# A change to a kernel

A Trainium2 kernel in raw Bass for eight cores. Each change is traced through the code before it is run; then its result is given, and at the end why.

## The inputs

From the reference program:

~~~python
D_MODEL = 1024
BATCH = 1
SEQ = 512
DEPTH = 1
MEM_LEN = 256
MLA_HEADS = 8
MLA_Q_RANK = 256
MLA_KV_RANK = 128
MLA_NOPE = 64
MLA_ROPE = 32
MLA_V = 64
ROPE_THETA = 10000.0
SB_HEADS = 8
SB_HEAD_DIM = 64
X_HEADS = 4
X_HEAD_DIM = 128
D_FF = -(-8 * D_MODEL // (3 * 256)) * 256
Q_BLOCK = 128
EPS = 1e-6
SB_WIDTH = SB_HEADS * SB_HEAD_DIM
IN_SPLITS = (MLA_Q_RANK, MLA_KV_RANK, MLA_ROPE, SB_WIDTH, SB_WIDTH, SB_WIDTH, D_MODEL, D_MODEL)
D_IN = MLA_Q_RANK + MLA_KV_RANK + MLA_ROPE + 3 * SB_WIDTH + 2 * D_MODEL
kernel_name = "hybrid_mla_stickbreaking_gated_block"
_drawn_inputs = setup_inputs
def setup_inputs(seed: int = 0) -> dict:
    key = jax.random.key(seed)
    ks = jax.random.split(key, 24)
    def w(k, shape, fan_in):
        return jax.random.normal(k, shape, jnp.float32) * (fan_in ** -0.5)
    def gain(k, shape):
        return 1.0 + 0.01 * jax.random.normal(k, shape, jnp.float32)
    L = DEPTH
    return {
        "x": jax.random.normal(ks[0], (BATCH, SEQ, D_MODEL), jnp.float32),
        "mem": jax.random.normal(ks[1], (BATCH, MEM_LEN, D_MODEL), jnp.float32),
        "positions": jnp.broadcast_to(jnp.arange(SEQ, dtype=jnp.int32)[None, :], (BATCH, SEQ)),
        "g_mix": gain(ks[2], (L, D_MODEL)),
        "w_in": w(ks[3], (L, D_MODEL, D_IN), D_MODEL),
        "b_gate": 0.01 * jax.random.normal(ks[4], (L, 2, D_MODEL), jnp.float32),
        "g_q_lat": gain(ks[5], (L, MLA_Q_RANK)),
        "w_uq": w(ks[6], (L, MLA_Q_RANK, MLA_HEADS * (MLA_NOPE + MLA_ROPE)), MLA_Q_RANK),
        "g_kv_lat": gain(ks[7], (L, MLA_KV_RANK)),
        "w_ukv": w(ks[8], (L, MLA_KV_RANK, MLA_HEADS * (MLA_NOPE + MLA_V)), MLA_KV_RANK),
        "w_a_proj": w(ks[9], (L, MLA_HEADS * MLA_V, D_MODEL), MLA_HEADS * MLA_V),
        "w_b_proj": w(ks[10], (L, SB_WIDTH, D_MODEL), SB_WIDTH),
        "w_o": w(ks[11], (L, D_MODEL, D_MODEL), D_MODEL),
        "g_x": gain(ks[12], (L, D_MODEL)),
        "g_mem": gain(ks[13], (L, D_MODEL)),
        "w_xq": w(ks[14], (L, D_MODEL, X_HEADS * X_HEAD_DIM), D_MODEL),
        "w_xkv": w(ks[15], (L, D_MODEL, 2 * X_HEADS * X_HEAD_DIM), D_MODEL),
        "w_xo": w(ks[16], (L, X_HEADS * X_HEAD_DIM, D_MODEL), X_HEADS * X_HEAD_DIM),
        "g_ffn": gain(ks[17], (L, D_MODEL)),
        "w_gate": w(ks[18], (L, D_MODEL, D_FF), D_MODEL),
        "w_up": w(ks[19], (L, D_MODEL, D_FF), D_MODEL),
        "w_down": w(ks[20], (L, D_FF, D_MODEL), D_FF),
        "g_final": gain(ks[21], (D_MODEL,)),
    }
def setup_inputs(seed=0):
    import zlib
    import numpy as np
    out = dict(_drawn_inputs(seed))
    spreads = {}
    factors = {'g_mix': 8.0,
     'b_gate': 8.0,
     'g_q_lat': 8.0,
     'g_kv_lat': 8.0,
     'g_x': 8.0,
     'g_mem': 8.0,
     'g_ffn': 8.0,
     'g_final': 5.482}
    for name, (base, spread) in spreads.items():
        noise = np.random.default_rng([zlib.crc32(name.encode()), seed]).standard_normal(out[name].shape)
        drawn = base * np.exp(spread * noise) if base else spread * noise
        out[name] = __import__('jax').numpy.asarray(drawn.astype(out[name].dtype))
    for name, factor in factors.items():
        out[name] = (out[name] * factor).astype(out[name].dtype)
    return out
~~~

## The kernel

This version passes the check below. Parts that the changes do not touch are left out, as marked.

~~~python
from contextlib import ExitStack
import concourse.bass as bass
import numpy as np
from concourse import mybir
from concourse.alu_op_type import AluOpType as ALU
F32 = mybir.dt.float32
F32R = mybir.dt.float32r
I32 = mybir.dt.int32
ACT = mybir.ActivationFunctionType
AX_X = mybir.AxisListType.X
CORES = 8
P = 128
S = 512
OWN = S // CORES
D = 1024
KD = D // P
NT = S // P
MEM = 256
NH, NOPE, ROPE, DV = 8, 64, 32, 64
QK = NOPE + ROPE
QR, KVR = 256, 128
SBD = 64
PAIRS = NH // 2
XH, XD = 4, 128
# ... lines 25 to 34 left out
KB = 1024
C_CQ, C_CKV, C_SBQ = 0, QR, QR + KVR + ROPE
C_SBK, C_SBV = C_SBQ + 512, C_SBQ + 1024
# ... lines 38 to 45 stand in the diff
         + [("xo", 2048)] * 2 + [("ffn", 2048)] * 22 + [("down", 2048)] * 11)
(U_CQ, U_SBK1, U_VB, U_SBQ, U_UQ, U_SBK2, U_XK, U_XV, U_A, U_B, U_XK2, U_WO, U_XQ, U_XV2, U_XO, U_F, U_DN, U_END) = (
    2, 3, 4, 6, 8, 13, 18, 19, 20, 22, 24, 25, 29, 31, 32, 34, 56, 67)
U_G = (9, 14)
OFFS = [0]
for _name, _cols in UNITS:
# ... lines 52 to 58 stand in the diff
HI_SLOT = (0, 1, 0, 1, 0, 0, 0, 0, 0, 0)
RING, S_X, S_M, S_H, S_SCORES, S_EARLY, S_MORE, S_HIGH, SLOTS = 7, 7, 8, 9, 10, 12, 14, 18, 19
CYCLE = [2, 14, 15, 16, 17, 3, 4, 5, 6, 10, 11, 12, 13, 0, 1]
# ... lines 62 to 68 stand in the diff
        def sb_at(name, shape, dt, off):
            size = int(np.prod(shape[1:])) * 4
            assert off + size <= 229344, (name, off, size)
            return nc.alloc_sbuf_tensor_at(name, shape, dt, offset=off)
        def sb(name, shape, dt=F32):
            off = at[0]
            at[0] += (int(np.prod(shape[1:])) * 4 + 31) // 32 * 32
            return sb_at(name, shape, dt, off)
# ... lines 77 to 80 left out
        def sem(name):
# ... lines 82 to 86 left out
        ident, ones = sb("ident", [P, P]), sb("ones", [P, P])
# ... lines 88 to 91 left out
        rs_own, rs_q, rs_x, rs_xs, rs_f = (sb(n, [P, 1]) for n in ("rs_own", "rs_q", "rs_x", "rs_xs", "rs_f"))
        rs_tok, rs_z, ss_c, rs_c = (sb(n, [P, NT]) for n in ("rs_tok", "rs_z", "ss_c", "rs_c"))
        stat = sb("stat", [P, 16])
        stat_x = sb("stat_x", [P, 16])
        key_rel = sb("key_rel", [P, NT])
        xo_t = sb("xo_t", [P, KD, OWN])
# ... lines 98 to 104 stand in the diff
        sq = sb("sq", [P, KD, OWN])
        gain_row = sb_at("gain_row", [P, S], F32, slot_x + 6 * KB)
        y_t = sb_at("y_t", [P, S], F32, at[0])
        h_own = sb("h_own", [P, KD, OWN])
# ... lines 109 to 115 stand in the diff
        act_row = [sb("act_row0", [P, S])]
        spare_rows = [slot_m, slot_m + 2 * KB] + [at[0] + 2 * KB * n for n in range(4)]
        act_row.append(sb("act_row1", [P, S]))
        dve_row = [sb(f"dve_row{n}", [P, S]) for n in range(3)]
        sp_hi = [sb_at(f"sp_hi{n}", [P, S], F32R, off) for n, off in enumerate(spare_rows[:4])]
        after_hi = [sb_at(f"after_hi{n}", [P, S], F32R, off) for n, off in enumerate(spare_rows[4:])]
        rope_tmp = sb("rope_tmp", [P, 256])
        c0 = at[0]
        mask_mla = sb("mask_mla", [P, S])
        c_raw = sb("c_raw", [P, NT, KVR + ROPE])
        kr_tmp, kr_one, kr = sb("kr_tmp", [P, NT, ROPE]), sb("kr_one", [P, NT, ROPE]), sb("kr", [P, NT, PAIRS, ROPE])
        cn_t, kr_t, q_abs = (sb(n, [P, S]) for n in ("cn_t", "kr_t", "q_abs"))
        q_rope = sb("q_rope", [P, 2, OWN])
        q_diag = sb("q_diag", [P, PAIRS, P])
        at[0] = max(at[0], c0 + 16 * KB)
# ... lines 131 to 138 left out
        probs, p_t, stick, sp = (sb_at(n, [P, NT, S], F32, a0 + 8 * KB * i) for i, n in enumerate(("probs", "p_t", "stick", "sp")))
        sp_after = [sb_at(f"sp_after{n}", [P, S], F32, a0 + 8 * KB + 2 * KB * n) for n in range(2)]
        sp_lo = sb_at("sp_lo", [P, NT, S], F32R, a0 + 24 * KB)
        after_lo = [sb_at(f"after_lo{n}", [P, S], F32R, a0 + 8 * KB + 2 * KB * n) for n in range(2)]
        o_lat = sb_at("o_lat", [P, S], F32, a0 + 12 * KB)
        xk, xv = sb_at("xk", [P, XH, MEM], F32, a0), sb_at("xv", [P, 2, S], F32, a0 + 4 * KB)
# ... lines 145 to 150 stand in the diff
        f_t = sb_at("f_t", [P, FF // P, OWN], F32, h0 + 8 * KB)
        f_s = [sb_at(f"f_s{n}", [P, 4, OWN], F32, h0 + 14 * KB + KB * n) for n in range(2)]
        mem_t, mem_lo = sb_at("mem_t", [P, KD, MEM], F32, at[0]), sb("mem_lo", [P, KD, MEM], F32R)
        rs_mem = sb("rs_mem", [P, MEM])
        xq_t = sb_at("xq_t", [P, XH, OWN], F32, at[0])
        mem_sq = sb("mem_sq", [P, MEM])
        xout_t = sb_at("xout_t", [P, XH, OWN], F32, at[0])
# ... lines 158 to 169 left out
        ps = [ctx.enter_context(nc.psum_tensor(f"ps{b}", [P, S], F32)) for b in range(8)]
        raw_in = [sem(f"raw_in{s}") for s in range(SLOTS)]
        x_in = [sem(f"x_in{c}") for c in range(len(X_CHUNKS))]
        va_in = [[sem(f"va_in{s}{p}") for p in range(len(V_PIECES[s]) - 1)] for s in range(2)]
        warm_ok, last_in = sem("warm_ok"), sem("last_in")
        small_in, xo_in, ukv_in, mem_in, y_out = map(sem, ("small_in", "xo_in", "ukv_in", "mem_in", "y_out"))
        pool_const, masks_ok, zero_ok, memsq_ok, pool_step = map(sem, ("pool_const", "masks_ok", "zero_ok", "memsq_ok", "pool_step"))
        dve_step, act_step = sem("dve_step"), sem("act_step")
        unit_done, stat_mm, rs_ok = sem("unit_done"), sem("stat_mm"), sem("rs_ok")
        hi_ok, lo_ok, sq_sum_ok = sem("hi_ok"), sem("lo_ok"), sem("sq_sum_ok")
        trig_arg, trig_ok = sem("trig_arg"), sem("trig_ok")
        h_own_ok, sq_own_ok, x_sum_ok, x_sq_ok, h_hi_ok, h_ok = map(sem, ("h_own_ok", "sq_own_ok", "x_sum_ok", "x_sq_ok", "h_hi_ok", "h_ok"))
        c_raw_ok, sbv_a_ok, sbv_b_ok, cn_ok, kr_ok, rs_z_ok = map(sem, ("c_raw_ok", "sbv_a_ok", "sbv_b_ok", "cn_ok", "kr_ok", "rs_z_ok"))
        cq_row_ok, cq_mm, cq_sum_ok, cq_t_ok, sq_q_ok = map(sem, ("cq_row_ok", "cq_mm", "cq_sum_ok", "cq_t_ok", "sq_q_ok"))
        qn_row_ok, rope_row_ok, nope_mm, rope_mm, q_diag_ok, q_rope_ok = map(
            sem, ("qn_row_ok", "rope_row_ok", "nope_mm", "rope_mm", "q_diag_ok", "q_rope_ok"))
        kt_mm, cn_t_ok, kr_t_ok, sbk_mm, sbk_ok, q_abs_mm, q_abs_ok = map(
            sem, ("kt_mm", "cn_t_ok", "kr_t_ok", "sbk_mm", "sbk_ok", "q_abs_mm", "q_abs_ok"))
        sbq_row_ok, sbq_mm, sbq_ok = map(sem, ("sbq_row_ok", "sbq_mm", "sbq_ok"))
# ... lines 189 to 195 stand in the diff
        tri_ok, sp_hi_ok, sp_lo_ok, after_hi_ok, after_lo_ok = map(sem, ("tri_ok", "sp_hi_ok", "sp_lo_ok", "after_hi_ok", "after_lo_ok"))
        row_ok, comb_mm = sem("row_ok"), sem("comb_mm")
        left_mm = sem("left_mm")
        m_a_ok, m_ok, x2_ok, h_x_ok, sq2_ok = map(sem, ("m_a_ok", "m_ok", "x2_ok", "h_x_ok", "sq2_ok"))
        xq_row_ok, xq_mm, xq_ok, xs_mm, xmax_ok, xe_ok, xp_ok, xt_mm, xp_t_ok, xpv_mm, xout_ok = map(
            sem, ("xq_row_ok", "xq_mm", "xq_ok", "xs_mm", "xmax_ok", "xe_ok", "xp_ok", "xt_mm", "xp_t_ok", "xpv_mm", "xout_ok"))
        x3_ok, h_f_ok, sq3_ok = map(sem, ("x3_ok", "h_f_ok", "sq3_ok"))
        f_row_ok, f_mm, f_exp_ok, f_ok = map(sem, ("f_row_ok", "f_mm", "f_exp_ok", "f_ok"))
        sides_ok, gain_ok, gain_mm, gain_row_ok = map(sem, ("sides_ok", "gain_ok", "gain_mm", "gain_row_ok"))
        sq4_ok, end_mm, y_ok = map(sem, ("sq4_ok", "end_mm", "y_ok"))
        def fl(ap):
            return ap.bitcast(F32)
        def cut(b, n, a=0):
            return ps[b][:, a:a + n * OWN].rearrange("p (k n) -> p k n", k=n)
# ... lines 210 to 215 left out
        def gain(row, n):
            return par[:, row:row + n].unsqueeze(2).to_broadcast([P, n, OWN])
        def tok(t):
            return slice(t * P, (t + 1) * P)
        class Steps:
            def __init__(self, eng, s):
                self.eng, self.sem, self.n = eng, s, 0
            def link(self, ins):
                ins.then_inc(self.sem, 1)
                self.n += 1
                self.eng.wait_ge(self.sem, self.n)
# ... lines 227 to 232 left out
        def _(sp_q):
            def unit(u):
                if SLOT[u] in SLOT[:u]:
                    sp_q.wait_ge(unit_done, max(v for v in range(u) if SLOT[v] == SLOT[u]) + 1)
                elif SLOT[u] == S_HIGH:
                    sp_q.wait_ge(unit_done, U_VB + 1)
# ... lines 239 to 281 left out
        def _(pe):
# ... lines 283 to 286 left out
            def by_depth(u, acts, bank, n, k_first=0, kts=4, start=True, stop=True):
                arrived(pe, u)
                w = w_raw[SLOT[u]]
                for kk in range(kts):
                    half = slice(kk % 2 * OWN, (kk % 2 + 1) * OWN)
# ... lines 292 to 316 left out
            def two_units(u, acts, ready, banks, k_first, start, between):
                pe.wait_ge(*ready(0))
                quarter(u, acts, banks[0], k_first, 0, start, False)
                pe.wait_ge(*ready(1))
                quarter(u + 1, acts, banks[0], k_first + 2, 0, False, True).then_inc(left_mm, 1)
                quarter(u, acts, banks[1], k_first, 1, start, False).then_inc(unit_done, 1)
                between()
                quarter(u + 1, acts, banks[1], k_first + 2, 1, False, True).then_inc(unit_done, 1)
# ... lines 325 to 335 left out
            def flip(bank, row, n):
                for k in range(n):
                    last = pe.transpose(ps[bank][:, tok(k)], row[:, tok(k)], ident[:, :])
                return last
            def values(s, first):
# ... lines 341 to 352 left out
                last.then_inc(unit_done, 1)
            def ones_products(n):
                for _ in range(n):
# ... lines 356 to 361 stand in the diff
            pe.wait_ge(x_sum_ok, 1)
            for t in range(NT):
                last = pe.matmul(ps[7][:, t:t + 1], x_sq[:, 0, tok(t)], ones[:, 0:1], start=True, stop=True)
            last.then_inc(stat_mm, 1)
            def sb_keys(s, m, bank):
# ... lines 367 to 372 left out
                last.then_inc(unit_done if m else sbk_mm, 1)
# ... lines 374 to 380 left out
            flip(7, act_row[0], 2).then_inc(cq_mm, 1)
# ... lines 382 to 388 left out
            def mem_keys(s, bank, first=0, steps=2 * KD):
# ... lines 390 to 396 left out
                if first + steps == 2 * KD:
                    last.then_inc(unit_done, 1)
            def mem_values(s, bank, first=0, steps=2 * KD):
# ... lines 400 to 407 left out
                if first + steps == 2 * KD:
                    last.then_inc(unit_done, 1)
# ... lines 410 to 413 left out
            for k in range(2):
                half = slice(k * OWN, (k + 1) * OWN)
# ... lines 416 to 419 left out
            last.then_inc(unit_done, 1)
# ... lines 421 to 431 left out
            flip(7, act_row[1], 4).then_inc(nope_mm, 1)
# ... lines 433 to 439 left out
            last.then_inc(q_abs_mm, 1)
            pe.wait_ge(rope_row_ok, 1)
            flip(6, dve_row[0], 2).then_inc(rope_mm, 1)
# ... lines 443 to 451 stand in the diff
            pe.wait_ge(sbv_b_ok, 4)
            sb_keys(5, 1, 3)
            pe.wait_ge(q_abs_ok, 1)
# ... lines 455 to 463 left out
            for i in range(PAIRS):
                r = slice(i * ROPE, (i + 1) * ROPE)
                pe.matmul(ps[i][:, :], q_rope[r, :, :], kr_t[r, :], start=False, stop=True).then_inc(s_mm, 1)
            pe.wait_ge(mem_lo_ok, 1)
            mem_keys(6, 6)
            pe.wait_ge(p_ok, PAIRS)
            for t in range(NT):
# ... lines 471 to 484 stand in the diff
                last.then_inc(z_mm, 1)
            pe.wait_ge(o_lat_ok, 1)
# ... lines 487 to 493 stand in the diff
            by_columns(U_A + 1, oa_t, 4, 2, False, True)
            def add_product(t, w, hi, lo):
                pe.matmul(ps[t][:, :], w[:, :], hi, start=False, stop=True, skip_group_check=True)
                return pe.matmul(ps[t][:, :], w[:, :], lo, start=False, stop=True, skip_group_check=True)
            pe.wait_ge(tri_ok, 2)
            for n, t in enumerate((3, 2, 1, 0)):
# ... lines 500 to 506 left out
                last.then_inc(w_mm, 1)
            def flip_part(n, i, bank):
                pe.wait_ge(row_ok, 2 * n + i - 1)
                for k in range(2):
                    last = pe.transpose(ps[bank][:, tok(k)], act_row[0][:, tok(2 * i + k)], ident[:, :])
                last.then_inc(comb_mm, 1)
# ... lines 513 to 518 left out
                                     start=n == 0 and i % 2 == 0, stop=True, skip_group_check=True)
                return last
            pe.wait_ge(a_ok, 1)
# ... lines 522 to 549 stand in the diff
            row_sums(7, 2)
            mem_values(9, 3, 3, 2)
            pe.wait_ge(xq_row_ok, 1)
            flip(6, act_row[1], 2).then_inc(xq_mm, 1)
# ... lines 554 to 567 left out
            for g, bank in enumerate((1, 4)):
                pe.wait_ge(xv_ok, g + 1)
                for h in (2 * g, 2 * g + 1):
                    for j in range(2):
# ... lines 572 to 578 stand in the diff
                    pe.wait_ge(f_ok, b - 1)
                flip(3 + b % 2, act_row[b % 2], FN[b] // P).then_inc(f_mm, 1)
            for b in range(NFB):
                kts = 1024 // FN[b]
                for j in range(KD // kts):
# ... lines 584 to 590 stand in the diff
                        turn(b - 1)
                    if b == 1 and j == 1:
                        pe.wait_ge(x3_ok, 2)
# ... lines 594 to 605 left out
            for j in range(U_END - U_DN - 2):
# ... lines 607 to 615 left out
                last.then_inc(unit_done, 1)
            pe.wait_ge(f_ok, NFB)
            arrived(pe, U_END - 2)
            for part, u in enumerate((U_END - 2, U_END - 1)):
# ... lines 620 to 626 left out
                last.then_inc(unit_done, 1)
# ... lines 628 to 633 left out
        def _(act):
            steps = Steps(act, act_step)
            def inv_rms(dst, src, size):
                steps.link(act.activation(dst, src, ACT.Ln, scale=1.0 / size, bias=eps_c[0:dst.shape[0], :]))
                act.activation(dst, dst, ACT.Exp, scale=-0.5).then_inc(rs_ok, 1)
# ... lines 639 to 641 left out
            def split_hi(s, piece=0):
# ... lines 643 to 647 left out
                if HI_SLOT[s] in HI_SLOT[:s]:
                    act.wait_ge(unit_done, max(SPLIT[n] for n in range(s) if HI_SLOT[n] == HI_SLOT[s]) + 1)
                c = UNITS[u][1] // PIECES[s]
# ... lines 651 to 656 stand in the diff
            act.activation(ones_r[:, :], neg_ones[:, :], ACT.Copy).then_inc(tri_ok, 1)
            act.wait_ge(small_in, 16)
            for k in range(KD):
                act.wait_ge(x_in[X_CHUNK[k]], 16)
                act.activation(h_hi[:, k, :], x_t[:, k, :], ACT.Copy, scale=par[:, R_MIX + k:R_MIX + k + 1]).then_inc(h_hi_ok, 1)
                if k:
                    act.activation(x_sq[:, k, :], x_t[:, k, :], ACT.Square).then_inc(x_sq_ok, 1)
# ... lines 664 to 670 stand in the diff
            inv_rms(rs_tok[:, :], ps[7][:, 0:NT], D)
            act.wait_ge(unit_done, 2)
            for t in range(NT):
                act.wait_ge(c_raw_ok, t + 1)
                act.activation(sbv[:, t, 0:VREST], ps[t][:, KVR + ROPE:VC], ACT.Copy, scale=rs_tok[:, t:t + 1]).then_inc(sbv_a_ok, 1)
# ... lines 676 to 679 left out
            act.activation(sbk[:, 0, :], ps[4][:, :], ACT.Copy).then_inc(sbk_ok, 1)
# ... lines 681 to 683 left out
            act.wait_ge(unit_done, U_CQ + 1)
            act.activation(act_row[0][:, 0:QR], ps[7][:, 0:QR], ACT.Copy, scale=rs_own[:, :]).then_inc(cq_row_ok, 1)
            act.wait_ge(unit_done, U_SBK1 + 1)
            act.activation(sbk[:, 1, :], ps[5][:, :], ACT.Copy).then_inc(sbk_ok, 1)
# ... lines 688 to 690 left out
            act.activation(cos_t[:, :, :], turns[:, :, :], ACT.Sin, bias=half_pi_c).then_inc(trig_ok, 1)
# ... lines 692 to 696 left out
            def rest_out(t):
                act.activation(sbv[:, t, VREST:S], ps[t][:, 0:VC], ACT.Copy, scale=rs_tok[:, t:t + 1]).then_inc(sbv_b_ok, 1)
            act.wait_ge(unit_done, U_VB + 2)
            for t in range(NT):
                rest_out(t)
            act.wait_ge(unit_done, U_UQ + 1)
            act.activation(act_row[1][:, :], ps[5][:, :], ACT.Copy, scale=rs_q[:, :]).then_inc(qn_row_ok, 1)
            act.wait_ge(kt_mm, 1)
            act.activation(cn_t[:, :], ps[0][:, :], ACT.Copy, scale=par[:, R_KV:R_KV + 1]).then_inc(cn_t_ok, 1)
# ... lines 706 to 713 stand in the diff
            act.activation(sbk[:, 2, :], ps[2][:, :], ACT.Copy).then_inc(sbk_ok, 1)
            gate_exp(0)
            act.wait_ge(mem_stat, 1)
            inv_rms(rs_mem[:, :], ps[1][:, 0:MEM], D)
            act.wait_ge(unit_done, U_SBK2 + 1)
            act.activation(sbk[:, 3, :], ps[3][:, :], ACT.Copy).then_inc(sbk_ok, 1)
            def keys_out(u, n, bank):
                act.wait_ge(unit_done, u + 1)
                act.activation(xk[:, 2 * n:2 * n + 2, :], ps[bank][:, :].rearrange("p (h n) -> p h n", h=2), ACT.Copy).then_inc(xk_ok, 1)
            def values_out(u, n, bank):
                act.wait_ge(unit_done, u + 1)
                act.activation(xv[:, :, 256 * n:256 * (n + 1)], ps[bank][:, :].rearrange("p (t n) -> p t n", t=2), ACT.Copy).then_inc(xv_ok, 1)
            act.wait_ge(mn_ok, 1)
            act.wait_ge(unit_done, SLOT.index(S_HIGH) + 1)
            act.activation(mem_hi[:, :, :], mem_t[:, :, :], ACT.Copy).then_inc(mem_hi_ok, 1)
# ... lines 729 to 733 left out
            for t in range(2):
                act.wait_ge(p_t_mm, t + 1)
                act.activation(p_t[:, t, :], ps[t][:, :], ACT.Copy).then_inc(pt_act_ok, 1)
# ... lines 737 to 741 left out
            act.activation(o_lat[:, :], ps[5][:, :], ACT.Copy, scale=par[:, R_KV:R_KV + 1]).then_inc(o_lat_ok, 1)
            def soft_hi(n):
                act.wait_ge(sp_ok, n + 1)
                act.activation(sp_hi[3 - n][:, :], sp[:, 3 - n, :], ACT.Copy).then_inc(sp_hi_ok, 1)
            def sums_hi(n):
                act.wait_ge(sums_ok, n + 1)
                act.activation(after_hi[n][:, :], sp_after[n][:, :], ACT.Copy).then_inc(after_hi_ok, 1)
            for n, t in enumerate((3, 2, 1, 0)):
# ... lines 750 to 752 left out
                act.activation(stick[:, t, :], stick[:, t, :], ACT.Ln, bias=one_c).then_inc(l_ok, 1)
# ... lines 754 to 758 left out
            def row_out(i, bank):
                act.activation(act_row[0][:, i * 256:(i + 1) * 256], ps[bank][:, 0:256], ACT.Copy).then_inc(row_ok, 1)
            def rows_out(left, u, banks):
                act.wait_ge(left_mm, left)
                row_out(0, banks[0])
                act.wait_ge(unit_done, u + 1)
                row_out(1, banks[1])
# ... lines 766 to 785 stand in the diff
            squares(x2_t, x2_ok, sq2_ok)
            act.wait_ge(unit_done, U_XQ + 2)
            act.activation(act_row[1][:, 0:256], ps[4][:, 0:256], ACT.Copy).then_inc(xq_row_ok, 1)
# ... lines 789 to 791 left out
            for h in range(2):
                act.activation(xp[:, h, :], ps[2][:, h * MEM:(h + 1) * MEM], ACT.Exp,
                               bias=stat_x[:, 4 + h:5 + h], scale=rs_xs[:, :], accum_out=stat_x[:, 8 + h:9 + h]).then_inc(xe_ok, 1)
            act.wait_ge(xt_mm, 1)
            act.activation(xp_t[:, :, :], ps[0][:, :].rearrange("p (k n) -> p k n", k=4), ACT.Copy).then_inc(xp_t_ok, 1)
# ... lines 797 to 801 left out
            def hidden_exp(b):
# ... lines 803 to 806 left out
                act.activation(f_e[b % 2][:, 0:n, :], gate_up(b)[:, :, 0, :], ACT.Exp, scale=-1.0).then_inc(f_exp_ok, 1)
            for b in range(NFB):
                if b:
                    hidden_exp(b - 1)
                act.wait_ge(unit_done, min(U_F + 4 * b + 4, U_DN))
                act.activation(act_row[b % 2][:, 0:FN[b]], ps[b % 2][:, 0:FN[b]], ACT.Copy, scale=rs_f[:, :]).then_inc(f_row_ok, 1)
            hidden_exp(NFB - 1)
            for i in range(2):
                act.wait_ge(unit_done, U_END - 1 + i)
# ... lines 816 to 820 left out
        def _(pool):
# ... lines 822 to 830 left out
            pool.affine_select(out=neg_tri[:, :], in_=neg_tri[:, :], compare_op=ALU.is_ge, fill=0.0, base=0,
                               pattern=[[-1, P]], channel_multiplier=1).then_inc(pool_const, 1)
# ... lines 833 to 850 left out
        def _(dve):
# ... lines 852 to 858 left out
            dve.memset(ones[:, :], 1.0).then_inc(warm_ok, 1)
# ... lines 860 to 864 left out
            for k in range(KD):
# ... lines 866 to 868 left out
                dve.scalar_tensor_tensor(out=h_lo[:, k, :], in0=x_t[:, k, :], scalar=par[:, R_MIX + k:R_MIX + k + 1],
                                         in1=fl(h_hi[:, k, :]), op0=ALU.mult, op1=ALU.subtract).then_inc(h_ok, 1)
# ... lines 871 to 877 left out
            dve.tensor_tensor(h_own[:, :, :], xo_t[:, :, :], gain(R_MIX, KD), ALU.mult).then_inc(h_own_ok, 1)
# ... lines 879 to 882 left out
            dve.wait_ge(unit_done, 2)
            for t in range(NT):
                dve.tensor_scalar(c_raw[:, t, :], ps[t][:, 0:KVR + ROPE], rs_tok[:, t:t + 1], None, ALU.mult).then_inc(c_raw_ok, 1)
# ... lines 886 to 894 left out
            for unit in (4096.0, 1.0):
                steps.link(dve.tensor_scalar(tn, a, 1.0 / (2 * np.pi * unit), magic, ALU.mult, ALU.add))
                steps.link(dve.tensor_scalar(tn, tn, magic, unit, ALU.subtract, ALU.mult))
                for c in (c1, c2, c3):
                    steps.link(dve.scalar_tensor_tensor(out=a, in0=tn, scalar=-c, in1=a, op0=ALU.mult, op1=ALU.add))
            pi32 = 3.1415925
            steps.link(dve.tensor_scalar(a, a, pi32, -pi32, ALU.min, ALU.max))
# ... lines 902 to 911 stand in the diff
            dve.tensor_tensor(cq_t[:, :, :], cq_sum[:, :, :], gain(R_Q, 2), ALU.mult).then_inc(cq_t_ok, 1)
            split_lo(4)
            def rope(out, tmp, src, trig):
                h = ROPE // 2
                dve.tensor_tensor(tmp(0, h), src(h, ROPE), trig(sin_t, 0, h), ALU.mult)
                dve.tensor_tensor(tmp(h, ROPE), src(0, h), trig(sin_t, h, ROPE), ALU.mult)
# ... lines 918 to 926 left out
            for t in range(NT):
                dve.tensor_scalar(cn[:, t, :], c_raw[:, t, 0:KVR], rs_c[:, t:t + 1], None, ALU.mult).then_inc(cn_ok, 1)
            dve.tensor_scalar(rs_z[:, :], rs_tok[:, :], SB_SCALE, None, ALU.mult).then_inc(rs_z_ok, 1)
            dve.wait_ge(unit_done, U_SBQ + 2)
            dve.tensor_scalar(dve_row[1][:, :], ps[4][:, :], rs_own[:, :], None, ALU.mult).then_inc(sbq_row_ok, 1)
            dve.wait_ge(rs_ok, 4)
            dve.wait_ge(unit_done, U_UQ + 1)
# ... lines 934 to 948 left out
            gate_row(0)
            dve.wait_ge(rope_mm, 1)
            dve.reduce_sum(q_rope[:, :, :], halves_of(6, 2), AX_X).then_inc(q_rope_ok, 1)
# ... lines 952 to 962 stand in the diff
                                                in1=rs_mem[:, :], op0=ALU.mult, op1=ALU.mult)
            last.then_inc(mn_ok, 1)
            sigmoid(0)
# ... lines 966 to 969 left out
            for i in range(PAIRS):
                dve.wait_ge(s_mm, i + 1)
                dve.tensor_tensor_reduce(out=probs[:, i, :], in0=ps[i][:, :], in1=mask_mla[:, :], scale=-MLA_SCALE, scalar=3.0e38,
                                         op0=ALU.add, op1=ALU.min, accum_out=stat[:, i:i + 1]).then_inc(s_min_ok, 1)
            dve.wait_ge(e_ok, PAIRS)
            steps.link(dve.reciprocal(stat[:, 8:12], stat[:, 4:8]))
            for i in range(PAIRS):
                dve.tensor_scalar(probs[:, i, :], probs[:, i, :], stat[:, 8 + i:9 + i], None, ALU.mult).then_inc(p_ok, 1)
            gate_row(1)
# ... lines 979 to 985 stand in the diff
                if n == 2:
                    split_lo(7, 1)
                dve.wait_ge(z_mm, n + 1)
                z = ps[t][:, :].rearrange("p (h n) -> p h n", h=NH)
                dve.scalar_tensor_tensor(out=z, in0=z, scalar=rs_z[:, t:t + 1],
                                         in1=mask_sb[:, t:t + 1, :].to_broadcast([P, NH, OWN]), op0=ALU.mult, op1=ALU.add).then_inc(z_ok, 1)
            def softplus(n):
                t = 3 - n
                dve.wait_ge(l_ok, n + 1)
                dve.scalar_tensor_tensor(out=sp[:, t, :], in0=ps[t][:, :], scalar=0.0, in1=stick[:, t, :],
                                         op0=ALU.max, op1=ALU.add).then_inc(sp_ok, 1)
                if n in (1, 2):
# ... lines 998 to 1001 left out
                    dve.tensor_tensor(sp_after[n - 1][:, :], sp[:, t, :], earlier, ALU.add).then_inc(sums_ok, 1)
# ... lines 1003 to 1026 left out
            dve.wait_ge(unit_done, U_XV + 1)
            dve.tensor_copy(xv[:, :, 0:256], ps[7][:, :].rearrange("p (t n) -> p t n", t=2)).then_inc(xv_ok, 1)
            def halves(n):
# ... lines 1030 to 1037 stand in the diff
                    r = slice(half * OWN, (half + 1) * OWN)
                    dve.tensor_copy(ob_t[r, 2 * g:2 * g + 2, :],
# ... lines 1040 to 1049 stand in the diff
                    dve.tensor_tensor(new[:, f, :], cut(banks[i], 4), old[:, f, :], ALU.add).then_inc(added, 1)
                    dve.wait_ge(added, i + 1)
                    ins = dve.tensor_tensor(h[:, f, :], new[:, f, :], gain(row + 4 * i, 4), ALU.mult)
# ... lines 1053 to 1059 stand in the diff
            dve.tensor_copy(xq_t[:, :, :], cut(6, XH)).then_inc(xq_ok, 1)
            dve.wait_ge(rs_ok, 6)
            steps.link(dve.tensor_scalar(rs_xs[:, :], rs_x[:, :], X_SCALE, None, ALU.mult))
            dve.wait_ge(xs_mm, 1)
            steps.link(dve.reduce_max(stat_x[:, 0:2], ps[2][:, :].rearrange("p (h n) -> p h n", h=2), AX_X))
            dve.tensor_scalar(stat_x[:, 4:6], stat_x[:, 0:2], rs_xs[:, :], -1.0, ALU.mult, ALU.mult).then_inc(xmax_ok, 1)
            dve.wait_ge(xe_ok, 2)
            steps.link(dve.reciprocal(stat_x[:, 12:14], stat_x[:, 8:10]))
            for h in range(2):
                dve.tensor_scalar(xp[:, h, :], xp[:, h, :], stat_x[:, 12 + h:13 + h], None, ALU.mult).then_inc(xp_ok, 1)
# ... lines 1070 to 1076 stand in the diff
            dve.tensor_tensor(both_sides[:, :, :], ident[:, 0:OWN].unsqueeze(1).to_broadcast([P, 2, OWN]),
                              ident[:, OWN:P].unsqueeze(1).to_broadcast([P, 2, OWN]), ALU.add).then_inc(sides_ok, 1)
            for b in range(NFB):
# ... lines 1080 to 1085 left out
                dve.tensor_tensor(f_t[:, 4 * b:4 * b + n, :], gate_up(b)[:, :, 1, :], s, ALU.mult).then_inc(f_ok, 1)
# ... lines 1087 to 1091 left out
            for i in range(2):
                c = slice(i * 256, (i + 1) * 256)
                dve.scalar_tensor_tensor(out=y_t[:, c], in0=ps[5 + i][:, 0:256], scalar=rs_end[:, :], in1=gain_row[:, c],
                                         op0=ALU.mult, op1=ALU.mult).then_inc(y_ok, 1)
def kernel(x, mem, positions, g_mix, w_in, b_gate, g_q_lat, w_uq, g_kv_lat, w_ukv, w_a_proj, w_b_proj, w_o, g_x, g_mem,
# ... lines 1097 to 1132 left out
    stream = cat([u.reshape(-1) for u in pieces + units[2:-1] + [units[-1][:, :1024], units[-1][:, 1024:]]])
    kv = w_ukv.reshape(KVR, NH, NOPE + DV)
    uk = kv[:, :, :NOPE].reshape(KVR, PAIRS, 2 * NOPE).transpose(2, 1, 0).reshape(P, S)
    ukv = _np.ascontiguousarray(cat([uk, kv[:, :, NOPE:].reshape(KVR, S)], 1))
    def feature_rows(a):
# ... lines 1138 to 1144 stand in the diff
    x_rows = cat([x_rows[:, k0:k1].reshape(-1) for k0, k1 in X_CHUNKS])
    in_maps = []
    for c in range(CORES):
        mine = slice(c * OWN, (c + 1) * OWN)
        query = key[mine]
        pos = cat([positions.reshape(NT, P).T, cat([positions[mine], positions[mine]])[:, None]], 1)
# ... lines 1151 to 1157 stand in the diff
    build(nc, *args)
    r = _run(nc, in_maps, core_ids=list(range(CORES)))
    return cat([r.results[c]["y"].reshape(2, OWN, PAIRS, P).transpose(1, 2, 0, 3).reshape(OWN, D) for c in range(CORES)], 0).reshape(1, S, D)
~~~

## The check

Each version is built for the chip and then run in the instruction-level simulator with its race detector on. The run must end, and the outputs must be finite and agree with the reference within bounds. A version can fail by a data race, a semaphore race, a deadlock, NaN or inf, wrong values, a read of memory that it has not written, or a refusal by the build. The simulator fills memory that was never written with NaN and refuses most reads of bytes that still belong to an earlier tile.

## Change 1, to the kernel above

~~~diff
--- before.py
+++ after.py
@@ -38,8 +38,8 @@
 C_G = C_SBV + 512
 VC = (KVR + ROPE + 512) // 2
 VREST = VC - KVR - ROPE
-R_MIX, R_X, R_MEM, R_FFN, R_FINAL, R_BIAS, R_Q = 0, 8, 16, 24, 32, 40, 56
-R_FREQ, R_QI, R_KI, R_POS, R_FIRST, R_KV, R_END = 58, 90, 91, 95, 100, 101, 102
+R_MIX, R_X, R_MEM, R_FFN, R_FINAL, R_Q = 0, 8, 16, 24, 32, 40
+R_FREQ, R_QI, R_KI, R_POS, R_FIRST, R_KV, R_END = 42, 74, 75, 79, 84, 85, 86
 UNITS = ([("va", 4 * VC)] * 2 + [("cq", KD * QR), ("sbk", 2048)] + [("vb", 4 * VC)] * 2 + [("sbq", 2048)] * 2
          + [("uq", 2 * NH * QK)] + [("gate", 2048)] * 4 + [("sbk", 2048)] + [("gate", 2048)] * 4 + [("xk", 2048), ("xv", 2048)]
          + [("a", 2048)] * 2 + [("b", 2048)] * 2 + [("xk", 2048)] + [("wo", 2048)] * 4 + [("xq", 2048)] * 2 + [("xv", 2048)]
@@ -52,7 +52,7 @@
     OFFS.append(OFFS[-1] + P * _cols)
 SPLIT = (0, 1, U_SBK1, U_VB, U_VB + 1, U_SBK2, U_XK, U_XV, U_XK2, U_XV2)
 PIECES = (4, 4, 2, 1, 1, 2, 1, 2, 1, 1)
-WARM = 13
+WARM = 10
 X_CHUNKS = ((0, 1), (1, 2), (2, 3), (3, 4), (4, 6), (6, 8))
 X_CHUNK = [c for c, (k0, k1) in enumerate(X_CHUNKS) for _ in range(k0, k1)]
 V_PIECES = (((0, 1), (1, 2), (2, 3), (3, 4)), ((0, 2), (2, 4)))
@@ -62,7 +62,7 @@
 SLOT = list(range(S_H)) + [0, 1, 2, 3, 4, S_HIGH, 5, 6, S_X, S_M] + list(range(RING)) + [S_X, 10, S_H, 11, 12, 13, 0, 1]
 SLOT += [CYCLE[n % len(CYCLE)] for n in range(U_END - len(SLOT))]
 TURN = [SLOT[:u + 1].count(SLOT[u]) for u in range(U_END)]
-def build(nc, x, xo, mem, small, ukv, stream, out):
+def build(nc, x, xo, mem, small, bias, ukv, stream, out):
     with ExitStack() as ctx:
         arena0 = 16512
         at = [arena0]
@@ -98,7 +98,7 @@
         slot_x = at[0]
         x2_t, x3_t, gain_end, h_x = (sb(n, [P, KD, OWN]) for n in ("x2_t", "x3_t", "gain_end", "h_x"))
         slot_m = at[0]
-        m_a, m_t = sb("m_a", [P, KD, OWN]), sb("m_t", [P, KD, OWN])
+        m_a, m_t = sb("m_a", [P, S]), sb("m_t", [P, KD, OWN])
         slot_h = at[0]
         h_f = sb("h_f", [P, KD, OWN])
         f_e = [sb(f"f_e{n}", [P, 4, OWN]) for n in range(2)]
@@ -109,7 +109,7 @@
         cq_sum, cq_t, sq_q = (sb(n, [P, 2, OWN]) for n in ("cq_sum", "cq_t", "sq_q"))
         oa_t, ob_t = sb("oa_t", [P, PAIRS, OWN]), sb("ob_t", [P, PAIRS, OWN])
         xp = sb_at("xp", [P, 2, MEM], F32, at[0])
-        sig = sb("sig", [P, 16, OWN])
+        sig = sb("sig", [P, 2, S])
         xp_t = sb("xp_t", [P, 4, P])
         sq_sum = sb("sq_sum", [P, OWN])
         rs_end = sb("rs_end", [P, 1])
@@ -145,6 +145,7 @@
         b0 = region(16 * KB)
         x_sq = sb_at("x_sq", [P, KD, S], F32, b0)
         sbk, sbv = sb_at("sbk", [P, PAIRS, S], F32, b0), sb_at("sbv", [P, NT, S], F32, b0 + 8 * KB)
+        b_gate = sb_at("b_gate", [1, 4, S], F32, b0 + 8 * KB)
         h0 = region(16 * KB)
         w_hi = [sb_at(f"w_hi{s}", [P, 2048], F32R, h0 + 8 * KB * s) for s in range(2)]
         mem_hi = sb_at("mem_hi", [P, KD, MEM], F32R, h0 + 8 * KB)
@@ -189,7 +190,7 @@
         s_mm, s_min_ok, e_ok, p_ok, p_t_mm, pt_act_ok, pt_dve_ok = map(
             sem, ("s_mm", "s_min_ok", "e_ok", "p_ok", "p_t_mm", "pt_act_ok", "pt_dve_ok"))
         o_lat_mm, o_lat_ok, uv_mm, oa_ok = map(sem, ("o_lat_mm", "o_lat_ok", "uv_mm", "oa_ok"))
-        g_row_ok, g_mm, g_bias_ok, g_exp_ok, sig_ok = map(sem, ("g_row_ok", "g_mm", "g_bias_ok", "g_exp_ok", "sig_ok"))
+        bias_in, bias_mm, bias_ok, g_ok, g_exp_ok = map(sem, ("bias_in", "bias_mm", "bias_ok", "g_ok", "g_exp_ok"))
         z_mm, z_ok, l_ok, sp_ok, sums_ok, w_mm, a_ok, pvb_mm, ob_ok = map(
             sem, ("z_mm", "z_ok", "l_ok", "sp_ok", "sums_ok", "w_mm", "a_ok", "pvb_mm", "ob_ok"))
         mem_stat, mn_ok, mem_hi_ok, mem_lo_ok, xv_ok, xk_ok = map(sem, ("mem_stat", "mn_ok", "mem_hi_ok", "mem_lo_ok", "xv_ok", "xk_ok"))
@@ -356,6 +357,11 @@
                     pe.matmul(ps[0][:, 0:P], ones[:, :], ones[:, :], start=True, stop=True)
             pe.wait_ge(warm_ok, 1)
             ones_products(WARM)
+            pe.wait_ge(bias_in, 16)
+            for g in range(2):
+                for side in range(2):
+                    last = pe.matmul(ps[5 + g][side * OWN:(side + 1) * OWN, :], ones[0:1, 0:OWN], b_gate[:, 2 * g + side, :], start=True, stop=True)
+                last.then_inc(bias_mm, 1)
             values(0, True)
             values(1, True)
             pe.wait_ge(pool_const, 1)
@@ -443,9 +449,6 @@
             flip(7, dve_row[1], 4).then_inc(sbq_mm, 1)
             pe.wait_ge(sbv_b_ok, 3)
             sb_keys(5, 0, 2)
-            pe.wait_ge(sbq_ok, 2)
-            pe.wait_ge(g_row_ok, 1)
-            flip(7, dve_row[2], 4).then_inc(g_mm, 1)
             pe.wait_ge(kr_t_ok, 1)
             pe.wait_ge(memsq_ok, 1)
             pe.matmul(ps[1][:, 0:MEM], ones[:, :], mem_sum[:, :], start=True, stop=True).then_inc(mem_stat, 1)
@@ -471,14 +474,12 @@
                 for i in range(PAIRS):
                     last = pe.transpose(ps[t][:, tok(i)], probs[:, i, tok(t)], ident[:, :])
                 last.then_inc(p_t_mm, 1)
-            pe.wait_ge(g_bias_ok, 1)
-            pe.wait_ge(g_row_ok, 2)
-            flip(7, dve_row[2], 4).then_inc(g_mm, 1)
-            pe.wait_ge(pt_act_ok, 2)
-            pe.wait_ge(pt_dve_ok, 2)
+            pe.wait_ge(g_ok, 2)
             for t in range(NT):
+                pe.wait_ge(pt_act_ok if t < 2 else pt_dve_ok, t % 2 + 1)
                 last = pe.matmul(ps[5][:, :], cn[:, t, :], p_t[:, t, :], start=t == 0, stop=t == NT - 1)
             last.then_inc(o_lat_mm, 1)
+            pe.wait_ge(sbq_ok, 2)
             for t in (3, 2, 1, 0):
                 for i in range(PAIRS):
                     last = pe.matmul(ps[t][:, tok(i)], sbk[:, i, tok(t)], sbq_diag[:, i, :], start=i == 0, stop=True, skip_group_check=True)
@@ -487,7 +488,6 @@
             for i in range(PAIRS):
                 last = pe.matmul(ps[5][:, tok(i)], w_kv[:, S + i * P:S + (i + 1) * P], o_lat[:, tok(i)], start=True, stop=True)
             last.then_inc(uv_mm, 1)
-            pe.wait_ge(g_bias_ok, 2)
             mem_values(7, 7)
             pe.wait_ge(oa_ok, 2)
             by_columns(U_A, oa_t, 4, 0, True, False)
@@ -522,28 +522,25 @@
             values_product(0, 3, range(PAIRS))
             pe.wait_ge(a_ok, 2)
             values_product(1, 2, range(PAIRS))
-            flip_part(1, 0, 7)
-            flip_part(1, 1, 5)
             for pairs in ((0, 1), (2, 3)):
                 for n, t in ((2, 1), (3, 0)):
                     pe.wait_ge(a_ok, n + 1)
                     last = values_product(n, t, pairs)
                 last.then_inc(pvb_mm, 1)
             two_units(U_B, ob_t, lambda j: (ob_ok, 2 * j + 2), (0, 1), 0, True, lambda: None)
-            pe.wait_ge(m_a_ok, 2)
             mem_keys(8, 5, 0, 10)
-            flip_part(2, 0, 7)
-            flip_part(2, 1, 6)
+            flip_part(1, 0, 7)
+            flip_part(1, 1, 6)
             mem_keys(8, 5, 10, 6)
             pe.wait_ge(m_ok, 1)
             for j in range(2):
                 for part in range(2):
                     last = quarter(U_WO + j, m_t, 2 + part, 2 * j, part, j == 0, False)
                 last.then_inc(unit_done, 1)
-            two_units(U_WO + 2, m_t, lambda j: (m_ok, 2), (2, 3), 4, False, lambda: flip_part(3, 0, 0))
+            two_units(U_WO + 2, m_t, lambda j: (m_ok, 2), (2, 3), 4, False, lambda: flip_part(2, 0, 0))
             pe.wait_ge(h_x_ok, 1)
             by_columns(U_XQ, h_x, 4, 0, True, False, 256)
-            flip_part(3, 1, 1)
+            flip_part(2, 1, 1)
             mem_values(9, 3, 0, 3)
             pe.wait_ge(h_x_ok, 2)
             by_columns(U_XQ + 1, h_x, 4, 4, False, True, 256)
@@ -572,7 +569,7 @@
                         last = pe.matmul(ps[bank][:, h % 2 * OWN:(h % 2 + 1) * OWN], xv[:, j, tok(h)], xp_t[:, 2 * (h % 2) + j, half_of(h)],
                                          start=j == 0, stop=j == 1)
                 last.then_inc(xpv_mm, 1)
-            two_units(U_XO, xout_t, lambda j: (xout_ok, j + 1), (5, 6), 0, True, lambda: flip_part(4, 0, 7))
+            two_units(U_XO, xout_t, lambda j: (xout_ok, j + 1), (5, 6), 0, True, lambda: flip_part(3, 0, 7))
             def turn(b):
                 pe.wait_ge(f_row_ok, b + 1)
                 if b >= 2:
@@ -584,7 +581,7 @@
                     pe.wait_ge(h_f_ok, (j * kts + kts - 1) // 4 + 1)
                     by_columns(U_F + 4 * b + j, h_f, b % 2, j * kts, j == 0, (j + 1) * kts == KD, FN[b])
                     if b + j == 0:
-                        flip_part(4, 1, 2)
+                        flip_part(3, 1, 2)
                     if b == 0 and j == 3:
                         row_sums(3, 3)
                     if b and j == 0:
@@ -651,6 +648,7 @@
                 part = slice(piece * c, (piece + 1) * c)
                 act.activation(w_hi[HI_SLOT[s]][:, part], w_raw[SLOT[u]][:, part], ACT.Copy).then_inc(hi_ok, 1)
             act.dma_start(par[:, :], small).then_inc(small_in, 16)
+            act.dma_start(b_gate[:, :, :], bias).then_inc(bias_in, 16)
             act.preload_act_table_set("natural_log_exp_and_others")
             act.wait_ge(pool_const, 1)
             act.activation(tri_r[:, :], neg_tri[:, :], ACT.Copy).then_inc(tri_ok, 1)
@@ -664,7 +662,9 @@
                 split_hi(k // 4, k % 4)
             act.wait_ge(xo_in, 16)
             act.activation(sq[:, :, :], xo_t[:, :, :], ACT.Square).then_inc(sq_own_ok, 1)
-            act.wait_ge(pool_const, 1)
+            act.wait_ge(bias_mm, 2)
+            act.activation(sig[:, 0, :], ps[5][:, :], ACT.Copy).then_inc(bias_ok, 1)
+            act.activation(sig[:, 1, :], ps[6][:, :], ACT.Copy).then_inc(bias_ok, 1)
             split_hi(2, 0)
             split_hi(2, 1)
             act.wait_ge(stat_mm, 1)
@@ -706,8 +706,8 @@
             split_hi(5, 0)
             split_hi(5, 1)
             def gate_exp(g):
-                act.wait_ge(g_bias_ok, g + 1)
-                act.activation(sig[:, KD * g:KD * (g + 1), :], sig[:, KD * g:KD * (g + 1), :], ACT.Exp, scale=-1.0).then_inc(g_exp_ok, 1)
+                act.wait_ge(g_ok, g + 1)
+                act.activation(sig[:, g, :], sig[:, g, :], ACT.Exp, scale=-1.0).then_inc(g_exp_ok, 1)
             act.wait_ge(q_abs_mm, 1)
             act.activation(q_abs[:, :], ps[5][:, :], ACT.Copy).then_inc(q_abs_ok, 1)
             act.wait_ge(sbk_mm, 2)
@@ -766,20 +766,17 @@
             for n, t in enumerate((3, 2, 1, 0)):
                 act.wait_ge(w_mm, n + 1)
                 act.activation(stick[:, t, :], ps[t][:, :], ACT.Exp).then_inc(a_ok, 1)
-                if n == 1:
-                    act.wait_ge(unit_done, U_A + 2)
-                    for i in range(2):
-                        c = slice(i * 256, (i + 1) * 256)
-                        act.activation(act_row[0][:, c], ps[4][:, c], ACT.Copy).then_inc(row_ok, 1)
+            gate_exp(1)
             split_hi(8)
-            gate_exp(1)
             def square(i, src, ready, done):
                 act.wait_ge(ready, i + 1)
                 act.activation(sq[:, 4 * i:4 * i + 4, :], src[:, 4 * i:4 * i + 4, :], ACT.Square).then_inc(done, 1)
             def squares(src, ready, done):
                 square(0, src, ready, done)
                 square(1, src, ready, done)
-            rows_out(1, U_B + 1, (0, 1))
+            for i in range(2):
+                act.wait_ge(comb_mm, i + 1)
+                act.activation(m_t[:, 4 * i:4 * i + 4, :], cut((7, 6)[i], 4), ACT.Copy).then_inc(m_ok, 1)
             keys_out(U_XK2, 1, 5)
             split_hi(9)
             rows_out(2, U_WO + 3, (2, 3))
@@ -902,10 +899,9 @@
             dve.scalar_tensor_tensor(out=tn, in0=a, scalar=-1.0, in1=a, op0=ALU.mult, op1=ALU.min).then_inc(trig_arg, 1)
             def gate_row(g):
                 dve.wait_ge(unit_done, U_G[g] + 4)
-                dve.tensor_scalar(dve_row[2][:, :], ps[4 + g][:, :], rs_own[:, :], None, ALU.mult).then_inc(g_row_ok, 1)
-            def gate_bias(g):
-                dve.wait_ge(g_mm, g + 1)
-                dve.tensor_tensor(sig[:, KD * g:KD * (g + 1), :], cut(7, KD), gain(R_BIAS + KD * g, KD), ALU.add).then_inc(g_bias_ok, 1)
+                dve.wait_ge(bias_ok, g + 1)
+                dve.scalar_tensor_tensor(out=sig[:, g, :], in0=ps[4 + g][:, :], scalar=rs_own[:, :], in1=sig[:, g, :],
+                                         op0=ALU.mult, op1=ALU.add).then_inc(g_ok, 1)
             dve.wait_ge(cq_mm, 1)
             dve.reduce_sum(cq_sum[:, :, :], halves_of(7, 2), AX_X).then_inc(cq_sum_ok, 1)
             dve.wait_ge(cq_sum_ok, 1)
@@ -952,11 +948,10 @@
             dve.wait_ge(sbq_mm, 1)
             diagonal(sbq_diag, 7, sbq_ok)
             def sigmoid(g):
-                half = sig[:, KD * g:KD * (g + 1), :]
+                half = sig[:, g, :]
                 dve.wait_ge(g_exp_ok, g + 1)
                 steps.link(dve.tensor_scalar(half, half, 1.0, None, ALU.add))
                 steps.link(dve.reciprocal(half, half))
-            gate_bias(0)
             dve.wait_ge(rs_ok, 5)
             for k in range(KD):
                 last = dve.scalar_tensor_tensor(out=mem_t[:, k, :], in0=mem_t[:, k, :], scalar=par[:, R_MEM + k:R_MEM + k + 1],
@@ -979,7 +974,6 @@
             for t in range(2, NT):
                 dve.wait_ge(p_t_mm, t + 1)
                 dve.tensor_copy(p_t[:, t, :], ps[t][:, :]).then_inc(pt_dve_ok, 1)
-            gate_bias(1)
             split_lo(7, 0)
             dve.wait_ge(rs_z_ok, 1)
             for n, t in enumerate((3, 2, 1, 0)):
@@ -1030,8 +1024,8 @@
                 for i in range(2):
                     dve.wait_ge(comb_mm, 2 * n + i - 1)
                     yield i, slice(4 * i, 4 * i + 4)
-            for i, f in halves(1):
-                dve.tensor_tensor(m_a[:, f, :], cut((7, 5)[i], 4), sig[:, f, :], ALU.mult).then_inc(m_a_ok, 1)
+            dve.wait_ge(unit_done, U_A + 2)
+            dve.tensor_tensor(m_a[:, :], ps[4][:, :], sig[:, 0, :], ALU.mult).then_inc(m_a_ok, 1)
             for g, bank in enumerate((6, 3)):
                 dve.wait_ge(pvb_mm, g + 1)
                 for half in range(2):
@@ -1040,10 +1034,15 @@
                                     ps[bank][r, 0:2 * P].rearrange("p (i n) -> p i n", i=2)[:, :, r]).then_inc(ob_ok, 1)
             split_lo(8)
             sigmoid(1)
-            dve.wait_ge(m_a_ok, 2)
-            for i, f in halves(2):
-                steps.link(dve.tensor_tensor(m_t[:, f, :], cut((7, 6)[i], 4), sig[:, KD + 4 * i:KD + 4 * i + 4, :], ALU.mult))
-                dve.tensor_tensor(m_t[:, f, :], m_t[:, f, :], m_a[:, f, :], ALU.add).then_inc(m_ok, 1)
+            dve.wait_ge(m_a_ok, 1)
+            for i in range(2):
+                c = slice(i * 256, (i + 1) * 256)
+                if i:
+                    dve.wait_ge(unit_done, U_B + 2)
+                else:
+                    dve.wait_ge(left_mm, 1)
+                steps.link(dve.tensor_tensor(act_row[0][:, c], ps[i][:, 0:256], sig[:, 1, c], ALU.mult))
+                dve.tensor_tensor(act_row[0][:, c], act_row[0][:, c], m_a[:, c], ALU.add).then_inc(row_ok, 1)
             split_lo(9)
             def residual(n, new, old, banks, added, h, row, done=None):
                 for i, f in halves(n):
@@ -1053,7 +1052,7 @@
                     if done:
                         ins.then_inc(done, 1)
                 return ins
-            residual(3, x2_t, xo_t, (0, 1), x2_ok, h_x, R_X, h_x_ok)
+            residual(2, x2_t, xo_t, (0, 1), x2_ok, h_x, R_X, h_x_ok)
             dve.wait_ge(stat_mm, 2)
             add_squares(sq2_ok, 2)
             dve.wait_ge(xq_mm, 1)
@@ -1070,7 +1069,7 @@
             for g, bank in enumerate((1, 4)):
                 dve.wait_ge(xpv_mm, g + 1)
                 dve.tensor_copy(xout_t[:, 2 * g:2 * g + 2, :], cut(bank, 2)).then_inc(xout_ok, 1)
-            residual(4, x3_t, x2_t, (7, 2), x3_ok, h_f, R_FFN, h_f_ok)
+            residual(3, x3_t, x2_t, (7, 2), x3_ok, h_f, R_FFN, h_f_ok)
             dve.wait_ge(stat_mm, 4)
             add_squares(sq3_ok, 2)
             dve.tensor_copy(gain_end[:, :, :], gain(R_FINAL, KD)).then_inc(gain_ok, 1)
@@ -1138,7 +1137,8 @@
         return _np.ascontiguousarray(a.T.reshape(-1, P, a.shape[0]).transpose(1, 0, 2))
     x, mem, positions = _np.asarray(x)[0], _np.asarray(mem)[0], _np.asarray(positions)[0]
     freq = (10000.0 ** (-_np.arange(0, ROPE, 2) / ROPE)).astype(_np.float32)
-    gains = [_np.asarray(g).reshape(-1, P).T for g in (g_mix, g_x, g_mem, g_ffn, g_final, b_gate, g_q_lat)]
+    gains = [_np.asarray(g).reshape(-1, P).T for g in (g_mix, g_x, g_mem, g_ffn, g_final, g_q_lat)]
+    bias = _np.ascontiguousarray(_np.asarray(b_gate).reshape(2, 4, 2, P).transpose(0, 2, 1, 3)).reshape(1, 4, S)
     spread = _np.broadcast_to
     key = _np.arange(S, dtype=_np.float32)
     x_rows = feature_rows(x)
@@ -1151,7 +1151,7 @@
         small = _np.ascontiguousarray(cat(gains + [
             spread(cat([-freq, freq]), (P, ROPE)), cat([query, query])[:, None], key.reshape(NT, P).T,
             _np.ascontiguousarray(pos).view(_np.float32), spread(query[0], (P, 1)), _np.asarray(g_kv_lat).reshape(P, 1)], 1))
-        in_maps.append({"x": x_rows, "xo": feature_rows(x[mine]), "mem": feature_rows(mem), "small": small, "ukv": ukv, "stream": stream})
+        in_maps.append({"x": x_rows, "xo": feature_rows(x[mine]), "mem": feature_rows(mem), "small": small, "bias": bias, "ukv": ukv, "stream": stream})
     nc = _bacc.Bacc("TRN2", target_bir_lowering=False, num_devices=CORES)
     args = [nc.dram_tensor(n, a.shape, _mybir.dt.from_np(a.dtype), kind="ExternalInput").ap() for n, a in in_maps[0].items()]
     args.append(nc.dram_tensor("y", (P, S), _mybir.dt.float32, kind="ExternalOutput").ap())
~~~

### Trace

1. The diff, hunk by hunk.
 - `R_*`: the sixteen bias columns leave `par`; R_END goes from 102 to 86.
 - `WARM` goes from 13 to 10. `build` takes `bias`.
 - `m_a` becomes [P, S] and `sig` becomes [P, 2, S].
 - New `b_gate` [1, 4, S] at `b0 + 8 * KB`.
 - Semaphores: `g_row_ok, g_mm, g_bias_ok, sig_ok` leave; `bias_in, bias_mm, bias_ok, g_ok` arrive.
 - PE: four bias matmuls into banks 5 and 6; both gate flips leave; the `sbq_ok` wait moves to the z products; `flip_part` is renumbered 1 to 3.
 - ACT: bias DMA; bias copies into `sig`; gate exp per row; `m_t` copied from banks 7 and 6.
 - DVE: `gate_row` fused with the bias; `m_a` read from bank 4; the combined row is built in `act_row[0]`; `residual` takes 2 and 3.
 - Host: `bias` is rearranged to (1, 4, 512).

2. Sizes. Old `sig`: 16·64·4 = 4096 B per partition. New: 2·512·4 = 4096 B. `m_a`: 8·64·4 = 2048 B, and 512·4 = 2048 B. Nothing grows. In `par`: R_Q = 40, two columns, R_FREQ = 42, +32 = 74, 75, 79, 84, 85, 86. The gains list loses the sixteen bias columns, so the offsets agree.

3. Bias layout. The host turns (2, 1024) into [gate, 4, 2, 128] and transposes to [gate, side, 4, 128]: side 0 holds feature chunks 0, 2, 4, 6 and side 1 holds 1, 3, 5, 7. `2 * g + side` indexes row 0..3 of 512. Each matmul has K = 1, M = 64, N = 512 fp32, one full bank, with outputs starting at partition 0 or 64. These are legal starts, and the two outputs cover different quadrants, so the second `start=True` does not clear the first half's bits. `ones` is covered by `warm_ok`. The operands are legal.

4. Who owns the bytes of `b_gate`? `x_sq = sb_at("x_sq", [P, KD, S], F32, b0)` is 8·512·4 = 16384 B per partition, b0 to b0 + 16 KB. Slice k starts at b0 + 2048·k. `b_gate` is 4·512·4 = 8192 B on partition 0, from b0 + 8 KB to b0 + 16 KB. That is exactly `x_sq[0, 4:8, :]`. `sbv` has the same bytes, but is written only after `unit_done` reaches 2.
 The question is whether the squares for k = 4..7 come after the bias has landed and been read.

5. ACT's order, from the printed lines: `act.dma_start(b_gate[:, :, :], bias).then_inc(bias_in, 16)`, then the table preload, `wait_ge(pool_const, 1)`, two copies, `wait_ge(small_in, 16)`, then the loop.
 - k = 0: wait `x_in[0]`, write `h_hi`, `split_hi(0, 0)`.
 - k = 1: wait `x_in[1]`, write `h_hi` and `x_sq[:, 1, :]`, `split_hi(0, 1)`.
 - k = 4: wait `x_in[4]` (chunk (4, 6)), then `act.activation(x_sq[:, 4, :], x_t[:, 4, :], ACT.Square)`, which writes partition 0 at b0 + 8 KB, the first 2 KB of `b_gate`.
 - k = 7: wait `x_in[5]`, write the last 2 KB.
 Only after the loop and the `sq` square comes `act.wait_ge(bias_mm, 2)`.

6. Does an earlier wait close it? `bias_in` is awaited only by PE. `small_in` belongs to another DMA, issued just before on the same queue; the Trainium skill, on DMA, says that completion is not FIFO per issuing engine, and only the full increment means that all data landed. So `small_in` at 16 says nothing about `bias`. `x_in` also counts other transfers. `pool_const` comes from Pool.

7. Could `split_hi` order ACT behind PE? Its reuse wait runs only when `HI_SLOT[s] in HI_SLOT[:s]`. For s = 0 the prefix is empty; for s = 1, `HI_SLOT[1]` = 1 is not in (0,). No `unit_done` wait runs for pieces 0 to 7. Lines 643 to 647 are left out, but the change leaves them alone, and `bias_in` and `bias_mm` are new names, so no unchanged line can wait on them. An indirect order through `unit_done` in the left-out SP lines would need the x chunks 4 and 5 to be held back until PE had finished a unit; no printed line shows that. The printed `values` call comes after the bias matmuls, but the squares do not wait on it.

8. Consequence. The bias DMA's write and ACT's write of `x_sq[0, 4:8, :]` are unordered, and so are PE's read of `b_gate` and that ACT write. If the square lands first, the DMA overwrites squares that feed `x_sum_ok`; if it lands between DMA and matmul, the bias is replaced by squares. On either timing the accesses remain unordered.

9. Bias banks. ACT copies banks 5 and 6 into `sig` after `bias_mm` reaches 2, then issues `split_hi(2, ...)`. PE's second key product into bank 5 needs those later high parts, so it sits behind the copies. `gate_row` waits on `bias_ok`. This closes.

10. Gate handoff. `gate_row(g)` reads `ps[4 + g]` and increments `g_ok`; PE waits `g_ok` ≥ 2 before the latent product into bank 5, and bank 4 is written again later, at U_A. The flips into bank 7 are gone, and `sbq_ok` ≥ 2 still precedes `mem_values(7, 7)`. `p_t` waits: t = 0, 1 need `pt_act_ok` 1, 2; t = 2, 3 need `pt_dve_ok` 1, 2. Good.

11. Renumbered rows. `flip_part(1, i)` waits `row_ok` 1, 2 from DVE; ACT waits `comb_mm` 1, 2 before copying banks 7 and 6 to `m_t`. `rows_out(2, ...)` then raises `row_ok` to 3, 4 and rewrites `act_row[0]` after those flips. `residual(2)` waits `comb_mm` 3, 4; `residual(3)` waits 5, 6. DVE reads bank 0 after `left_mm` 1 and bank 1 after unit U_B + 1. The counts agree.

12. Weighing. The later handoffs close. The early overlay of `b_gate` on the upper half of `x_sq` does not: its only ACT-side wait, `bias_mm`, stands after all eight squares. This holds on every schedule the printed waits allow and is met at the start of the run, before any wrong sum could reach an output. The expected first failure is an unordered access pair in SBUF.

Verdict before the run: it fails with a data race (chance of passing: 8 in 100).

### Result

The version failed with a data race.

~~~text
RaceCondition: Single-core race (core 0)
WRITE(x_sq_140) without proper synchronization with prior op READ(b_gate_143) which is PE instruction #11, but this WRITE is only synchronized with PE instructions through #0.
Prior Instruction I-358 :  PE Matmult wait:S[bias_in]>=16 out=[dt.float32@ps5_set:[[512, 64], [1, 512]]] in=[dt.float32@b_gate_143_set:[[2048, 1], [1, 512]], dt.float32@ones_57_set:[[128, 1], [1, 64]]] start_tensor_calc=True stop_tensor_calc=True tile_size=(32, 64) tile_position=(0, 0) 
Current Instruction I-1631 : ACT Activation out=[dt.float32@x_sq_140_set+2048:[[4096, 128], [1, 512]]] in=[dt.float32@x_t_125_set+2048:[[4096, 128], [1, 512]], 0, 1, 0] func=ActivationFunctionType.Square  update:S[x_sq_ok]++1
~~~

## Why change 1 failed

Another version passed the same check. Against the failing version:

~~~diff
--- before.py
+++ after.py
@@ -115,6 +115,7 @@
         rs_end = sb("rs_end", [P, 1])
         act_row = [sb("act_row0", [P, S])]
         spare_rows = [slot_m, slot_m + 2 * KB] + [at[0] + 2 * KB * n for n in range(4)]
+        b_gate = sb_at("b_gate", [1, 4, S], F32, at[0])
         act_row.append(sb("act_row1", [P, S]))
         dve_row = [sb(f"dve_row{n}", [P, S]) for n in range(3)]
         sp_hi = [sb_at(f"sp_hi{n}", [P, S], F32R, off) for n, off in enumerate(spare_rows[:4])]
@@ -145,7 +146,6 @@
         b0 = region(16 * KB)
         x_sq = sb_at("x_sq", [P, KD, S], F32, b0)
         sbk, sbv = sb_at("sbk", [P, PAIRS, S], F32, b0), sb_at("sbv", [P, NT, S], F32, b0 + 8 * KB)
-        b_gate = sb_at("b_gate", [1, 4, S], F32, b0 + 8 * KB)
         h0 = region(16 * KB)
         w_hi = [sb_at(f"w_hi{s}", [P, 2048], F32R, h0 + 8 * KB * s) for s in range(2)]
         mem_hi = sb_at("mem_hi", [P, KD, MEM], F32R, h0 + 8 * KB)
@@ -1025,6 +1025,7 @@
                     dve.wait_ge(comb_mm, 2 * n + i - 1)
                     yield i, slice(4 * i, 4 * i + 4)
             dve.wait_ge(unit_done, U_A + 2)
+            dve.wait_ge(w_mm, NT)
             dve.tensor_tensor(m_a[:, :], ps[4][:, :], sig[:, 0, :], ALU.mult).then_inc(m_a_ok, 1)
             for g, bank in enumerate((6, 3)):
                 dve.wait_ge(pvb_mm, g + 1)
~~~

`b_gate` was placed at `b0 + 8 * KB`, and `x_sq` starts at `b0` with 2048 bytes per slice, so `b_gate` row 0 is `x_sq[:, 4, :]` on partition 0. The message's `x_sq_140_set+2048` counts elements: 4·512, so k = 4. With `WARM = 10`, PE instruction #11 is the first bias matmul, reading row 0. ACT's printed waits before this square are on `pool_const`, `small_in` and `x_in`; `bias_mm` is awaited only after the loop. Hence "only synchronized with PE instructions through #0".

The deciding rule is from the message: an overwrite must be ordered after the earlier read. The bias DMA and the squares are likewise unordered.

The repair moves `b_gate` to the `at[0]` after `act_row0`: 8 KB under `act_row[1]` and the three `dve_row`s. `act_row[1]`, and `sp_hi[2]`, `sp_hi[3]` and both `after_hi` on the same bytes, are written by ACT after its wait for `bias_mm` 2, and `dve_row[1]` after `unit_done` counts that follow the bias matmuls on PE. `dve_row[0]`'s writer is left out, and `dve_row[2]` has none printed. This is a cure.

The added `dve.wait_ge(w_mm, NT)` closes a second fault, inferred from the printed lines and not run alone: `m_a` shares `slot_m` with `sp_hi[0]`.

A chip would be exposed too: the Trainium skill's architecture page calls unsynced concurrent access a real hazard. Corrupted values there are not run.

The trace in hindsight. Steps 4 to 7 decided it: the byte overlay and the late `bias_mm` wait, the pair the message names. Step 7's caution about left-out lines is settled.

Step 12, "after all eight squares": ACT squares only k = 1 to 7, seven, under `if k:`.

Step 12, "The later handoffs close": false by the printed waits. `m_a` starts at `slot_m`, as does `sp_hi[0]`. DVE may write it once `unit_done` reaches U_A + 2, with no printed wait for PE's later `w_mm` products, whose `sp_hi` operands stand in left-out lines. Earlier, DVE waited for `comb_mm` from `flip_part(1, ...)`, after those products in PE order. Steps 10 and 11 checked counts and banks, not these bytes. The passing version lacks this fault; its own failure is not run.

Step 9 rested partly on left-out lines.

To carry over. When a change overlays a new buffer on old bytes, or moves a write of an overlaid buffer to an earlier wait, check every engine's access to those bytes under the other name for a wait that orders it.
